# A change to a kernel

A Trainium2 kernel in Tile. Each change is traced through the code before it is run; then its result is given, and at the end why.

## The inputs

From the reference program:

~~~python
D_MODEL = 2048
BATCH = 1
SEQ = 256
DEPTH = 2
N_A = DEPTH // 2
N_B = DEPTH - N_A
A_QK_DIM = 128
A_V_DIM = 2 * A_QK_DIM
A_HEADS = D_MODEL // A_V_DIM
A_WIDTH = A_HEADS * A_V_DIM
B_HEAD_DIM = 128
B_HEADS = D_MODEL // B_HEAD_DIM
B_WIDTH = B_HEADS * B_HEAD_DIM
BLOCK = 128
NEG = -1e30
EPS = 1e-5
DN_ALPHA = (2.0 * DEPTH) ** 0.25
DN_BETA = (8.0 * DEPTH) ** -0.25
DEPTH_2 = 1
GRID_W = 64
CTX_LEN = 256
N_MIXERS = 2
S5_GROUP = 16
S5_GROUPS = D_MODEL // S5_GROUP
S5_STATE = 64
S5_DT_MIN = 0.001
S5_DT_MAX = 0.1
HG_HEADS = 16
HG_DK = D_MODEL // HG_HEADS
HG_DV = D_MODEL // HG_HEADS
HG_CHUNK = 32
MLP_HIDDEN = 4 * D_MODEL
NORM_EPS = 1e-6
_drawn_inputs = setup_inputs
def setup_inputs(seed=0):
    out = dict(first_inputs(seed))
    for name, value in second_inputs(seed + 1).items():
        if name != "x":
            out[name + "_2"] = value
    return out
def setup_inputs(seed=0):
    import zlib
    import numpy as np
    out = dict(_drawn_inputs(seed))
    spreads = {}
    factors = {'b_mod': 5.731,
     'a_lam_q1': 7.892,
     'a_lam_k1': 8.0,
     'a_lam_q2': 8.0,
     'a_lam_k2': 6.597,
     'a_subln_g': 25.873,
     'kv_b_mod': 8.0,
     'ctx_2': 83.456,
     'c_ctx_2': 158.848,
     'norm_mix_pre_2': 3.799,
     'norm_mix_post_2': 4.011,
     'norm_mlp_pre_2': 3.584,
     'norm_mlp_post_2': 4.133,
     's5_a_re_2': 200.0,
     's5_a_im_2': 3.732,
     's5_log_dt_2': 4.764,
     's5_b_re_2': 4.348,
     's5_b_im_2': 4.294,
     's5_c_re_2': 4.315,
     's5_c_im_2': 4.269}
    for name, (base, spread) in spreads.items():
        noise = np.random.default_rng([zlib.crc32(name.encode()), seed]).standard_normal(out[name].shape)
        drawn = base * np.exp(spread * noise) if base else spread * noise
        out[name] = __import__('jax').numpy.asarray(drawn.astype(out[name].dtype))
    for name, factor in factors.items():
        out[name] = (out[name] * factor).astype(out[name].dtype)
    return out
~~~

## The kernel

This version passes the check below. Parts that the changes do not touch are left out, as marked.

~~~python
import itertools
import math
import numpy as np
import concourse.bass as bass
import concourse.tile as tile
from concourse import mybir
from concourse.masks import make_identity
F32 = mybir.dt.float32
F32R = mybir.dt.float32r
I32 = mybir.dt.int32
AF = mybir.ActivationFunctionType
ALU = mybir.AluOpType
# ... lines 13 to 16 left out
T = 256
KT = 16
# ... lines 19 to 32 left out
for _i, _n in enumerate(
    ["c", "c2", "cc"] + [f"bm0_{s}" for s in range(3)] + [f"bm1_{s}" for s in range(3)]
    + [f"bkv_{s}" for s in range(2)] + [f"bm2_{s}" for s in range(6)]
    + ["lg0", "lg1", "lb0", "lb1", "mixpre", "mixpost", "mlppre", "mlppost"]):
    VEC[_n] = _i
NV = len(VEC)
def view(t, off, dims):
    return bass.AP(tensor=t.tensor, offset=t.offset + off,
                   ap=[list(t.ap[0])] + [list(d) for d in dims])
def bc(ap, n):
    return bass.AP(tensor=ap.tensor, offset=ap.offset, ap=[list(d) for d in ap.ap] + [[0, n]])
class K:
    def __init__(self, tc, I, O):
        self.tc, self.nc, self.I, self.O = tc, tc.nc, I, O
# ... lines 47 to 55 left out
    def _split(self):
# ... lines 57 to 59 left out
        raw = self.raw.tile([128, 2048], F32, name=f"w{j}", tag="raw")
        nc.sync.dma_start(raw, self.items[j])
        H, L = [], []
        for s in range(2):
            h = self.hl.tile([128, 8, 128], F32R, name=f"wh{j}_{s}", tag="H")
            l = self.hl.tile([128, 8, 128], F32R, name=f"wl{j}_{s}", tag="L")
            src = raw[:, s * 1024:(s + 1) * 1024].rearrange("p (k c) -> p k c", c=128)
            nc.scalar.copy(h, src)
            nc.vector.tensor_sub(l, src, h)
            H.append(h)
            L.append(l)
        self.ready[j] = (H, L)
# ... lines 72 to 79 left out
    def mm_t(self, a):
        H, L = self.weights()
        ps = self.pj.tile([128, T], F32, name="pj", tag="pj")
        for kt in range(KT):
            h, l = H[kt // 8][:, kt % 8], L[kt // 8][:, kt % 8]
# ... lines 85 to 89 left out
    def mm_n(self, a, half):
        H, L = self.weights()
        if half == 0:
            self.vps = self.pj.tile([128, 2, T], F32, name="pjv", tag="pj")
        ps = self.vps
        for i in range(2):
            s = slice(i * 128, i * 128 + 128)
            for k in range(8):
                aH, aL = a(8 * half + k)
                h = H[k // 4].rearrange("p a c -> p (a c)")[:, (k % 4) * T:(k % 4 + 1) * T]
                l = L[k // 4].rearrange("p a c -> p (a c)")[:, (k % 4) * T:(k % 4 + 1) * T]
                self.nc.tensor.matmul(ps[:, i], aH[:, s], h, start=half == 0 and i == 0 and k == 0, stop=False)
                self.nc.tensor.matmul(ps[:, i], aH[:, s], l, start=False, stop=False)
                self.nc.tensor.matmul(ps[:, i], aL[:, s], h, start=False,
                                      stop=half == 1 and i == 1 and k == 7)
        return ps
    def gemv(self, w, width, seg, c, outs, biases):
# ... lines 107 to 109 left out
        for half in range(2):
            c0 = seg * 2048 + half * 1024
            g = acc = None
            npe = 0
            for ch in range(8):
# ... lines 115 to 118 left out
                if eng == "pe" or nv == 2 or (ch == 7 and g is not None):
                    if g is None:
# ... lines 121 to 127 left out
                else:
                    for s in range(2):
                        cc = self.cv[c][:, ch * 2 + s:ch * 2 + s + 1]
                        if acc is None:
# ... lines 132 to 138 left out
            if g is not None:
                gs = self.t1.tile([128, 256], F32, name="gs", tag="t1")
                nc.scalar.copy(gs, g)
                for b in range(2):
                    nc.tensor.matmul(r[:, b], gs[:, b * 128:b * 128 + 128], self.sel,
                                     start=b == 0, stop=b == 1 and acc is None)
            if acc is not None:
                for kt in range(8):
                    nc.tensor.matmul(r[:, kt % 2, kt // 2, 0:1], acc[:, kt * 128:kt * 128 + 128], self.ones,
                                     start=g is None and kt == 0, stop=kt == 7)
# ... lines 149 to 155 stand in the diff
        next(gen)
        self.bgq.append((name, gen))
    def policy(self, *engines):
        self.pol = itertools.cycle(engines)
    def bg(self, n=1, eng=None):
        for _ in range(n):
            e = eng or next(self.pol)
            if e and self.bgq:
                try:
                    self.bgq[0][1].send(e)
                except StopIteration:
                    self.bgq.pop(0)
    def bg_finish(self, name, eng="pe"):
        while any(n == name for n, _ in self.bgq):
            self.bg(1, eng)
    def rsqrt(self, v):
# ... lines 172 to 176 left out
        for _ in range(3):
# ... lines 178 to 187 left out
    def colsum(self, ps, src, first, last):
        for i in range(2):
            self.nc.tensor.matmul(ps[:, i:i + 1], src[:, i * 128:i * 128 + 128], self.ones,
# ... lines 191 to 199 left out
    def layer_norm_stats(self, z):
# ... lines 201 to 205 left out
        for q in range(4):
            s = slice(4 * q, 4 * q + 4)
            nc.vector.tensor_add(z[:, s], z[:, s], mb[:, None, :].to_broadcast([128, 4, T]))
            sq = self.sq.tile([128, 4, T], F32, name="sq", tag="sq")
            nc.scalar.activation(sq, z[:, s], AF.Square)
            for j in range(4):
                self.colsum(ps, sq[:, j], q == 0 and j == 0, q == 3 and j == 3)
        return self.spread(self.rstd(ps, 1.0 / 2048, LN_EPS))
    def small_bg(self, out, a, b, c, d):
        nc = self.nc
        o1 = self.vt.tile([128, KT], F32, name=out + "s")
        nc.vector.scalar_tensor_tensor(o1, b, 1.0, a, op0=ADD, op1=MUL)
        if c is None:
            return o1, d
        o2 = self.vt.tile([128, KT], F32, name=out + "b")
        nc.vector.scalar_tensor_tensor(o2, b, 1.0, c, op0=ADD, op1=MUL)
        nc.vector.tensor_add(o2, o2, d)
        return o1, o2
    def affine_split(self, src, S, B, dst, rb=None):
        nc = self.nc
        for j in range(KT):
            s, b = S[:, j:j + 1], B[:, j:j + 1]
            u = self.tmp("u")
            if rb is None:
                nc.vector.tensor_scalar(u, src[:, j], s, None, op0=MUL)
            else:
                nc.vector.scalar_tensor_tensor(u, src[:, j], s, rb, op0=MUL, op1=MUL)
            aH, aL = dst(j)
            nc.scalar.activation(aH, u, AF.Identity, bias=b)
            nc.vector.scalar_tensor_tensor(aL, u, b, aH, op0=ADD, op1=SUB)
    def pair(self, name):
        H, L = self.act_tile(F32R, name + "H"), self.act_tile(F32R, name + "L")
        return lambda kt: (H[:, kt], L[:, kt])
# ... lines 239 to 251 left out
            nc.vector.tensor_scalar(n, w, -1.0, None, op0=ADD)
            nc.vector.tensor_mul(q, q, w)
            nc.vector.tensor_add(n, n, q)
        else:
            nc.vector.scalar_tensor_tensor(n, q, 1.0, w, op0=ADD, op1=MUL)
        return n
    def cmul(self, o, a, b, t):
# ... lines 259 to 268 stand in the diff
    def s5_compact(self):
        nc, v = self.nc, self.nc.vector
        scr = self.scr
        s = [scr[:, i] for i in range(32)]
        are, aim, ldt = s[0], s[1], s[2]
        t4 = [s[3], s[4], s[5], s[6]]
        dt = self.s5_exp(ldt, t4)
        x, th = s[7], s[8]
        v.tensor_mul(x, are, dt)
        v.tensor_mul(th, aim, dt)
# ... lines 279 to 286 left out
        nc.scalar.activation(s1, r, AF.Sin)
        nc.scalar.activation(s2, r, AF.Sin, scale=0.5)
        cm = s[14]
        v.scalar_tensor_tensor(cm, s2, -2.0, s2, op0=MUL, op1=MUL)
        dr, di = s[15], s[16]
        v.scalar_tensor_tensor(dr, cm, 1.0, em, op0=ADD, op1=MUL)
# ... lines 293 to 341 stand in the diff
            nc.scalar.copy(a[:, :, 1], cur[0])
# ... lines 343 to 349 stand in the diff
        v = self.nc.vector
        def rep(a):
            return bass.AP(tensor=a.tensor, offset=a.offset,
# ... lines 353 to 367 stand in the diff
            v.tensor_sub(wt[:, :, 0], f[0], f[1])
            self.s5_prod(t, bt[:, :, 0], bt[:, :, 1], lr, li, 1)
            v.tensor_add(wt[:, :, 1], f[0], f[1])
            nc.gpsimd.dma_start(self.d_b[b], wt.rearrange("p g r d x -> p g r (d x)")[:, :, :, 48:80])
            ws = self.s5p.tile([128, 8, 2, 128], F32, name="ws", tag="ws")
            for q in range(4):
                pt = self.m.tile([128, 4, 128], F32, name="wps", tag="m")
                for i in range(4):
                    gi, ri = q * 2 + i // 2, i % 2
                    nc.tensor.transpose(pt[:, i], wt[:, gi, ri].rearrange("p d x -> p (d x)"), self.idn)
                nc.scalar.copy(ws[:, 2 * q:2 * q + 2].rearrange("p g r x -> p (g r) x"), pt)
            nc.gpsimd.dma_start(self.d_w[b], ws.rearrange("p g r x -> p (g r x)"))
            yield
    def s5_outputs_table(self, W):
        nc, v = self.nc, self.nc.vector
# ... lines 383 to 399 stand in the diff
            nc.scalar.copy(vt[:, :, :, 144:160], cg[:, :, 1])
# ... lines 401 to 406 stand in the diff
            kk = self.m.tile([128, 4, 2, 64], F32, name="kps", tag="m")
            for i in range(4):
                for d in range(2):
                    for ri in range(2):
                        for g2 in range(2):
                            rows = slice(64 * g2, 64 * g2 + 64)
                            nc.tensor.matmul(kk[64 * g2:64 * g2 + 16, i, d], bb[rows, i, ri, 16 * d:16 * d + 16],
                                             vt[rows, i, ri, 96 * d:96 * d + 64], start=ri == 0, stop=ri == 1)
            for g2 in range(2):
                o = slice(64 * g2, 64 * g2 + 16)
                k2 = kk[o].rearrange("p g d (k h) -> p g d k h", h=16)
                nc.scalar.copy(z[o, :, 3:7], k2[:, :, 0])
                nc.scalar.copy(z[o, :, 0:3], k2[:, :, 1, 0:3])
                idb = self.idn[o, o]
                v.tensor_mul(dg[o], bc(self.dcol[o, 4 * hb:4 * hb + 4], 16),
# ... lines 422 to 439 stand in the diff
        o2 = self.m.tile([128, 8, 64], F32, name="o2", tag="m")
        for g in range(8):
            nc.tensor.transpose(o2[:, g], uc[:, g].rearrange("p a b -> p (a b)"), self.idn[:64, :64])
        nc.scalar.copy(dst, o2)
    def chunk_inputs(self, w, U, q, evac):
        nc = self.nc
        inc = [self.m.tile([128, 4, 2, 64], F32, name="inc", tag="m") for _ in range(2)]
        for i in range(4):
            gi = q * 4 + i
            for ri in range(2):
                for g2 in range(2):
                    for d in range(2):
                        rows = slice(64 * d, 64 * d + 64)
                        cols = slice(64 * g2, 64 * g2 + 64)
                        nc.tensor.matmul(inc[d][cols, i, ri], w[rows, gi, ri, cols], U(g2)[rows, gi],
# ... lines 455 to 457 left out
    def run(self):
        tc, nc, I = self.tc, self.nc, self.I
        from contextlib import ExitStack
        with ExitStack() as es:
# ... lines 462 to 465 left out
            self.d_m = dp.tile([8, 128, 512], F32, name="d_m")
            self.d_b = dp.tile([8, 128, 8, 2, 32], F32, name="d_b")
            self.d_lv = dp.tile([8, 128, 128], F32, name="d_lv")
            self.d_pw = dp.tile([128, 12, 256], F32, name="d_pw")
            self.cp = pool("consts", 1)
            self.vt = pool("vecs", 1)
            self.sm = pool("small", 6)
            self.raw = pool("raw", 4)
            self.t1 = pool("t1", 5)
            self.ga = pool("ga", 1)
            self.sq = pool("sq", 1)
            self.pj = pool("pj", 3, space=PSUM)
            self.m = pool("m", 5, space=PSUM)
# ... lines 479 to 487 stand in the diff
            self.mk = [mod(f"mk_{i}") for i in range(2)]
            self.m2 = [mod(f"m2_{i}") for i in range(6)]
# ... lines 490 to 505 stand in the diff
            items += [I["kv_k"][j] for j in range(16)] + [I["kv_v"][j] for j in range(16)]
            items += [I["b_in"][h + 16 * i] for h in range(16) for i in range(2)]
            items += [I["b_out"][j] for j in range(16)]
            self.n_l1 = len(items)
            items += [I["glu"][j + 16 * i] for j in range(16) for i in range(2)]
            self.n_s5 = len(items)
            for q in range(4):
                items += [I["mlp_in"][q * 16 + j] for j in range(16)]
                items += [I["mlp_out"][q, j] for j in range(16)]
# ... lines 515 to 520 stand in the diff
            with tc.tile_pool(name="kv", bufs=32) as self.kv, tc.tile_pool(name="act1", bufs=3) as self.act, \
                    tc.tile_pool(name="hl1", bufs=6) as self.hl:
                self.layer1()
            with tc.tile_pool(name="s5s", bufs=2) as self.sp, tc.tile_pool(name="s5u", bufs=1) as self.up, \
                    tc.tile_pool(name="hl2", bufs=4) as self.hl:
                self.s5_mix()
            with tc.tile_pool(name="act3", bufs=5) as self.act, tc.tile_pool(name="hl3", bufs=6) as self.hl:
                self.mlp()
    def V(self, n):
        i = VEC[n] * KT
        return self.vecs[:, i:i + KT]
    def consts(self):
        nc, I = self.nc, self.I
        cp = self.cp
        self.vecs = cp.tile([128, NV * KT], F32, name="vecs")
        nc.sync.dma_start(self.vecs, I["vecs"])
        lam = cp.tile([128, 6], F32, name="lam")
        nc.sync.dma_start(lam, I["lam"])
        self.subg = cp.tile([128, 2], F32, name="subg")
        self.dcol = cp.tile([128, 64], F32, name="dcol")
        nc.sync.dma_start(self.dcol, I["s5d"])
        self.bf = cp.tile([16, 1], F32, name="bf")
        nc.sync.dma_start(self.bf, I["bf"])
# ... lines 544 to 552 left out
        cs = cp.tile([128, 3 * KT], F32, name="csilu")
        nc.scalar.activation(th, self.vecs[:, 0:3 * KT], AF.Tanh, scale=0.5)
        nc.vector.scalar_tensor_tensor(cs, th, 1.0, self.vecs[:, 0:3 * KT], op0=ADD, op1=MUL)
        nc.vector.tensor_scalar(cs, cs, 0.5, None, op0=MUL)
        for i, n in enumerate(("c", "c2", "cc")):
            self.cv[n] = cs[:, i * KT:(i + 1) * KT]
        for n in ("c", "c2"):
# ... lines 560 to 562 left out
            if n == "c2":
# ... lines 564 to 577 left out
        self.dm = cp.tile([128, 384], F32, name="dm")
        ji = self.sq.tile([128, 384], I32, name="ji", tag="sq")
        nc.gpsimd.iota(ji[:, 0:128], pattern=[[1, 128]], base=0, channel_multiplier=-1)
        nc.gpsimd.iota(ji[:, 128:384], pattern=[[1, 256]], base=-128, channel_multiplier=-1)
        nc.vector.tensor_copy(self.dm, ji)
        fut = self.ga.tile([128, 384], F32, name="fut", tag="gacc")
        nc.vector.tensor_scalar(fut, self.dm, 0.5, -1e30, op0=ALU.is_gt, op1=MUL)
        nc.vector.tensor_add(self.dm, self.dm, fut)
    def a_order(self):
        o = []
        for h in range(8):
            for base in (16, 0, 32, 48):
                o += [base + 2 * h, base + 2 * h + 1]
# ... lines 591 to 607 stand in the diff
        m0 = self.m0
        s1 = self.vt.tile([128, KT], F32, name="s1_0")
        nc.vector.tensor_scalar(s1, m0[1], 1.0, None, op0=ADD)
        self.upto(self.n_l0)
        self.prefetch(2)
        h_ = self.pair("h")
        self.affine_split(self.x, s1, m0[0], h_)
# ... lines 615 to 624 left out
        def scores(h, i):
            slope = 2.0 ** (-8.0 * (h + 1) / 8)
            n = 128 * (i + 1)
            ps = self.m.tile([128, 2, n], F32, name="sc", tag="m")
# ... lines 629 to 632 left out
            for c in range(2):
                nc.vector.scalar_tensor_tensor(pp[:, c], self.dm[:, off:off + n], slope, ps[:, c], op0=MUL, op1=ADD)
# ... lines 635 to 645 left out
        def trans():
# ... lines 647 to 650 left out
            nc.scalar.copy(aT, ps)
        def pv():
            ps = self.m.tile([128, 2, T], F32, name="pv", tag="m")
            for e in range(2):
                es = slice(e * 128, e * 128 + 128)
# ... lines 656 to 658 left out
            nc.scalar.copy(o, ps)
# ... lines 660 to 670 left out
        def gate(h):
            rb = self.spread(st["r"])
            for e in range(2):
                j = 2 * h + e
                f = self.tmp("of")
                nc.vector.tensor_mul(f, o[:, e], rb)
                aH, aL = o_(j)
                nc.scalar.copy(aH, f)
                nc.vector.tensor_sub(aL, f, aH)
# ... lines 680 to 687 stand in the diff
                ps = self.mm_t(h_)
                if i == 0 and prev is not None:
                    trans()
                nc.scalar.copy(kT[:, i], ps)
                step()
            if prev is not None:
                pv()
            for i in range(2):
                ps = self.mm_t(h_)
                nc.scalar.mul(qT[:, i], ps, QS)
                if prev is not None:
# ... lines 699 to 703 left out
                step()
            for i in range(2):
                ps = self.mm_n(h_, i)
                if i:
                    nc.scalar.copy(v, ps)
                scores(h, i)
                step()
            for i in range(2):
# ... lines 712 to 715 left out
                step()
# ... lines 717 to 722 left out
        self.bg_finish("m0_2")
        self.out_norm(o_, m0[2])
    def out_norm(self, o_, gate):
# ... lines 726 to 728 left out
        for j in range(KT):
# ... lines 730 to 735 left out
            self.bg()
        self.colsum(self.zsum, z[:, KT - 1], False, True)
    def layer1(self):
        nc, V = self.nc, self.V
        z = self.x
        for i in (1, 0):
            self.bg_finish(f"mk_{i}")
        self.upto(self.n_l1)
        self.prefetch(2)
        S, B = self.small_bg("lk", V("lg0"), self.mk[1], V("lb0"), self.mk[0])
# ... lines 746 to 749 left out
        nc.gpsimd.dma_start(wz, self.I["wz"])
        wzH = self.t1.tile([128, KT, 16], F32R, name="wzH", tag="t1")
        wzL = self.t1.tile([128, KT, 16], F32R, name="wzL", tag="t1")
        nc.scalar.copy(wzH, wz)
# ... lines 754 to 760 left out
        for j in range(KT):
            nc.vector.scalar_tensor_tensor(z[:, j], z[:, j], V("lg0")[:, j:j + 1], rb, op0=MUL, op1=MUL)
            nc.scalar.activation(z[:, j], z[:, j], AF.Identity, bias=V("lb0")[:, j:j + 1])
# ... lines 764 to 773 left out
        nc.vector.tensor_tensor_scan(F, self.ones[:16].to_broadcast([16, T]), fa, 0.0, op0=MUL, op1=ADD)
        nid = self.cp.tile([16, 16], F32, name="nid")
        nc.vector.tensor_scalar(nid, self.idn[:16, :16], -1.0, None, op0=MUL)
        fp = self.m.tile([128, 2, 16], F32, name="fp", tag="m")
        for i in range(2):
            nc.tensor.transpose(fp[:, i], F[:, i * 128:i * 128 + 128], self.idn[:16, :16])
# ... lines 780 to 787 stand in the diff
                t = self.kv.tile([128, T], F32, name=f"k{j}", tag="kv")
                nc.scalar.copy(t, ps)
                kT.append(t)
            else:
                ps = self.mm_n(k_, j % 2)
                if j % 2:
                    for h in range(2):
# ... lines 795 to 808 stand in the diff
        nc.vector.tensor_scalar(s1, self.m1[1], 1.0, None, op0=ADD)
        h_ = self.pair("h1")
        self.affine_split(self.x, s1, self.m1[0], h_)
        mask = self.dm
        nc.vector.tensor_scalar(mask, mask, -1e29, -1e30, op0=ALU.is_lt, op1=MUL)
        ws = self.ga.tile([128, 1280], F32, name="ws1", tag="ws1")
# ... lines 815 to 818 left out
        def scores(h):
# ... lines 820 to 827 left out
            for i in range(2):
                r = slice(128 * i, 256 * i + 128)
# ... lines 830 to 834 left out
            for i in range(2):
                r = slice(128 * i, 256 * i + 128)
                nc.vector.tensor_scalar(a[:, r], a[:, r], r2[:, i:i + 1], None, op0=MUL)
        def trans():
# ... lines 839 to 841 left out
            nc.scalar.copy(aT, ps)
        def pv(h):
            ps = self.m.tile([128, T], F32, name="pv1", tag="m")
            nc.tensor.matmul(ps[:, 0:128], v[h][:, 0], aT[:, 0:128], start=True, stop=True)
            nc.tensor.matmul(ps[:, 128:256], v[h][:, 0], aT[:, 128:256], start=True, stop=False)
            nc.tensor.matmul(ps[:, 128:256], v[h][:, 1], aT[:, 256:384], start=False, stop=True)
            f = self.tmp("of1")
            nc.vector.scalar_tensor_tensor(f, ps, 0.5, sg, op0=MUL, op1=MUL)
            aH = self.kv.tile([128, T], F32R, name=f"oH{h}", tag="kv")
            aL = self.kv.tile([128, T], F32R, name=f"oL{h}", tag="kv")
# ... lines 852 to 866 stand in the diff
            t = self.tmp("tg1")
            nc.scalar.activation(t, ps, AF.Tanh, scale=0.5)
# ... lines 869 to 878 stand in the diff
        self.bg_finish("m1_2")
        self.out_norm(lambda kt: o[kt], self.m1[2])
        rb = self.layer_norm_stats(z)
        ps = self.m.tile([128, 2], F32, name="rs1", tag="m")
        for j in range(KT):
            nc.vector.scalar_tensor_tensor(z[:, j], z[:, j], V("lg1")[:, j:j + 1], rb, op0=MUL, op1=MUL)
            nc.scalar.activation(z[:, j], z[:, j], AF.Identity, bias=V("lb1")[:, j:j + 1])
            sq = self.tmp("xsq")
            nc.scalar.activation(sq, z[:, j], AF.Square)
            self.colsum(ps, sq, j == 0, j == KT - 1)
        self.rb = self.spread(self.rstd(ps, 1.0 / 2048, RMS_EPS))
    def ctx_states(self, S, B):
        nc, v = self.nc, self.nc.vector
        sx = self.act.tile([128, 4096], F32, name="ctx_ws", tag="act")
        U = sx[:, 0:1024].rearrange("p (g a c) -> p g a c", g=2, a=8)
        inc = sx[:, 1024:2048].rearrange("p (g r c) -> p g r c", r=2, c=64)
        t1, t2 = sx[:, 2048:2560], sx[:, 2560:3072]
        pw = sx[:, 3072:3456].rearrange("p (l b c) -> p l b c", l=6, b=2)
        flat = inc.rearrange("p g r c -> p (g r) c")
        for b in range(8):
            w = self.raw.tile([128, 8, 2, 128], F32, name="wc", tag="raw")
            nc.sync.dma_start(w.rearrange("p g r x -> p (g r x)"), self.d_w[b])
            nc.gpsimd.dma_start(pw.rearrange("p l b c -> p (l b) c"), self.d_pw[:, :, 32 * b:32 * b + 32])
            for g2 in range(2):
                j = 8 * g2 + b
                u = self.tmp("uc_u")
                nc.gpsimd.dma_start(u, self.I["ctx"][:, j])
                v.scalar_tensor_tensor(u, u, S[:, j:j + 1], self.rbc, op0=MUL, op1=MUL)
                nc.scalar.activation(u, u, AF.Identity, bias=B[:, j:j + 1])
                self.to_chunks(u, U[:, g2])
            yield
            for q in range(2):
                def evac(d, ps):
                    dst = inc.rearrange("p (g d) r c -> p g d r c", d=2)[:, :, d]
                    nc.scalar.copy(dst, ps if d == 0 else view(ps, 63, [[128, 4], [64, 2], [-1, 64]]))
                self.chunk_inputs(w, lambda g2: U[:, g2], q, evac)
                n = 64
                rows = slice(16 * q, 16 * q + 16)
                for lev in range(6):
                    n //= 2
                    A, Bm = bc(pw[:, lev, 0, rows], n), bc(pw[:, lev, 1, rows], n)
                    x1 = t1[:, 0:16 * n].rearrange("p (g c) -> p g c", c=n)
                    x2 = t2[:, 0:16 * n].rearrange("p (g c) -> p g c", c=n)
                    v.tensor_mul(x1, flat[:, :, 0:2 * n:2], A)
                    v.tensor_mul(x2.rearrange("p (g r) c -> p g r c", r=2),
                                 view(inc, 64, [[128, 8], [-64, 2], [2, n]]),
                                 Bm.rearrange("p (g r) c -> p g r c", r=2))
                    v.tensor_add(x1, x1, flat[:, :, 1:2 * n:2])
                    v.tensor_add(flat[:, :, 0:n], x1, x2)
                g = 8 * b + 4 * q
                v.tensor_copy(self.s0[:, g:g + 4].rearrange("p g d r -> p (g d) r"), inc[:, :, :, 0])
                yield
    def s5_mix(self):
        nc, V = self.nc, self.V
        v = nc.vector
        x, rb = self.x, self.rb
        S = [self.sp.tile([128, 32, 2, 2, 64], F32, name=f"S{i}", tag="S") for i in range(2)]
        U = self.up.tile([128, 128, 64], F32, name="U")
        S1, B1 = self.small_bg("p1", V("mixpre"), self.m2[1], None, self.m2[0])
        self.policy("pe")
        st = self.ga.tile([128, 8, 128], F32, name="scan_t", tag="ws1")
        nc.gpsimd.dma_start(st[:, 4:8].rearrange("p a b -> p (a b)").rearrange("p (b c) -> p b c", b=2),
                            self.d_pw[:, 0:2])
        A = st[:, 4:6].rearrange("p a b -> p (a b)").rearrange("p (g d r) -> p g d r", d=2, r=2)
        Bm = st[:, 6:8].rearrange("p a b -> p (a b)").rearrange("p (g d r) -> p g d r", d=2, r=2)
        for hf in range(2):
            for j in [4 * hf + i for i in range(4)] + [8 + 4 * hf + i for i in range(4)]:
# ... lines 946 to 952 stand in the diff
                for q in range(2):
                    gi = 8 * (b - 4 * hf) + 4 * q
                    def evac(d, ps):
                        if d == 0:
                            nc.scalar.copy(S[hf][:, gi:gi + 4, 0, :, 1:64], ps[:, :, :, 0:63])
                        else:
                            nc.scalar.copy(S[hf][:, gi:gi + 4, 1, :, 0:63], ps[:, :, :, 1:64])
                    self.chunk_inputs(w, lambda g2: U[:, 64 * g2 + 8 * b:64 * g2 + 8 * b + 8], q, evac)
            nc.scalar.copy(S[hf][:, :, 0, :, 0], self.s0[:, 32 * hf:32 * hf + 32, 0])
            nc.scalar.copy(S[hf][:, :, 1, :, 63], self.s0[:, 32 * hf:32 * hf + 32, 1])
        def state(hf, c, swap=False):
            dims = [[256, 32], [128 + 63 - 2 * c, 2], [-64 if swap else 64, 2]]
            return view(S[hf], c + (64 if swap else 0), dims)
# ... lines 966 to 971 left out
        for group in order:
            gs = [(hf, c, slice(32 * hf, 32 * hf + 32)) for hf, c in group]
# ... lines 974 to 980 left out
        self.bg(24)
        zR = [None, None]
        z_ = lambda kt: (zR[kt % 8 // 4][:, kt // 8, kt % 4, 0], zR[kt % 8 // 4][:, kt // 8, kt % 4, 1])
        for hf in range(2):
            zz = []
            for b in range(4 * hf, 4 * hf + 4):
# ... lines 987 to 989 left out
                nc.sync.dma_start(mt.rearrange("p a b -> p (a b)"), self.d_m[b])
                y = self.m.tile([128, 4, 8, 16], F32, name="y5", tag="m")
                for i in range(8):
                    gi = 8 * b + i
                    gl = gi - 32 * hf
                    for k in range(5):
                        for g2 in range(2):
                            rows = slice(64 * g2, 64 * g2 + 64)
                            o = y[rows, :, i]
                            if k == 0:
                                l, r = U[rows, 64 * g2 + gi], mt[rows, i]
# ... lines 1001 to 1004 left out
                y2 = self.sq.tile([128, 4, 8, 16], F32, name="y2", tag="sq")
                z = self.hl.tile([128, 4, 8, 16], F32, name="zz", tag="H")
# ... lines 1007 to 1011 left out
                zz.append(z)
            zR[hf] = self.zp(hf)
            for b in range(4 * hf, 4 * hf + 4):
                for g2 in range(2):
                    rows = slice(64 * g2, 64 * g2 + 64)
                    zt = self.m.tile([128, 64, 4], F32, name="zt", tag="m")
                    for t in range(4):
                        nc.tensor.transpose(zt[:, :, t], zz[b - 4 * hf][rows, t].rearrange("p g h -> p (g h)"),
                                            self.idn[rows, rows])
                    ztf = zt.rearrange("p c t -> p (c t)")
                    aH, aL = z_(8 * g2 + b)
# ... lines 1023 to 1025 left out
        self.policy("pe", None)
        y = U.rearrange("p g c -> p (g c)")[:, 0:4096].rearrange("p (j t) -> p j t", j=KT)
        ss = self.m.tile([128, 2], F32, name="ys", tag="m")
        pend = None
        for j in range(KT):
            pa = self.mm_t(z_)
            af = self.tmp("ga")
            nc.scalar.copy(af, pa)
            self.bg()
            pg = self.mm_t(z_)
            if pend is not None:
# ... lines 1037 to 1040 left out
            sq = self.tmp("ysq")
            nc.scalar.activation(sq, y[:, j], AF.Square)
            pend = sq
            self.bg()
        self.colsum(ss, pend, False, True)
        for i in (2, 4, 3):
            self.bg_finish(f"m2_{i}")
        rb = self.spread(self.rstd(ss, 0.25 / 2048, RMS_EPS))
        gs = self.vt.tile([128, KT], F32, name="gs1")
        v.scalar_tensor_tensor(gs, self.m2[2], 0.5, V("mixpost"), op0=MUL, op1=MUL)
        ss2 = self.m.tile([128, 2], F32, name="ys2", tag="m")
        for j in range(KT):
            v.scalar_tensor_tensor(y[:, j], y[:, j], gs[:, j:j + 1], rb, op0=MUL, op1=MUL)
            v.tensor_add(x[:, j], x[:, j], y[:, j])
            sq = self.tmp("ysq")
            nc.scalar.activation(sq, x[:, j], AF.Square)
            self.colsum(ss2, sq, j == 0, j == KT - 1)
# ... lines 1058 to 1060 left out
    def mlp(self):
        nc, V = self.nc, self.V
# ... lines 1063 to 1066 left out
        S2, B2 = self.small_bg("p2", V("mlppre"), self.m2[4], None, self.m2[3])
# ... lines 1068 to 1072 left out
        self.policy("dve", None, None)
        pend = None
        for q in range(4):
            for j in range(KT):
# ... lines 1077 to 1082 left out
                nc.scalar.copy(aH, f)
                v.tensor_sub(aL, f, aH)
                self.bg()
            for j in range(KT):
                ps = self.mm_t(d_)
                if q == 0:
                    nc.scalar.copy(acc[:, j], ps)
                else:
                    v.tensor_add(acc[:, j], acc[:, j], ps)
                if q == 3:
                    if pend is not None:
                        self.colsum(ss3, pend, j == 1, False)
                    sq = self.tmp("msq")
                    nc.scalar.activation(sq, acc[:, j], AF.Square)
                    pend = sq
                self.bg()
        self.colsum(ss3, pend, False, True)
        self.bg_finish("m2_5")
        rb = self.spread(self.rstd(ss3, 1.0 / 2048, RMS_EPS))
        gs2 = self.vt.tile([128, KT], F32, name="gs2")
        v.tensor_mul(gs2, self.m2[5], V("mlppost"))
# ... lines 1104 to 1108 left out
    def rms_rb(self, x, eps):
        ps = self.m.tile([128, 2], F32, name="rs", tag="m")
        for q in range(4):
            sq = self.sq.tile([128, 4, T], F32, name="sq", tag="sq")
            self.nc.scalar.activation(sq, x[:, 4 * q:4 * q + 4], AF.Square)
            for j in range(4):
                self.colsum(ps, sq[:, j], q == 0 and j == 0, q == 3 and j == 3)
# ... lines 1116 to 1128 left out
def _layout(i):
    a = {n: np.asarray(v) for n, v in i.items() if not n.startswith("hg_")}
    o = {}
    v = {"c": a["c"][0], "c2": a["c_2"][0], "cc": a["c_ctx_2"]}
    for s in range(3):
        v[f"bm0_{s}"] = a["b_mod"][0, s * 2048:(s + 1) * 2048]
        v[f"bm1_{s}"] = a["b_mod"][1, s * 2048:(s + 1) * 2048]
    for s in range(2):
        v[f"bkv_{s}"] = a["kv_b_mod"][s * 2048:(s + 1) * 2048]
        v[f"lg{s}"] = a["ln_g"][s]
        v[f"lb{s}"] = a["ln_b"][s]
    for s in range(6):
        v[f"bm2_{s}"] = a["b_mod_2"][0, s * 2048:(s + 1) * 2048]
    v["mixpre"], v["mixpost"] = a["norm_mix_pre_2"][0], a["norm_mix_post_2"][0]
# ... lines 1143 to 1152 left out
    o["ctx"] = _tr(a["ctx_2"][0])
# ... lines 1154 to 1172 left out
    o["s5b"] = np.stack([gb(a["s5_b_re_2"][0]), gb(a["s5_b_im_2"][0])], axis=2)
    o["s5c"] = np.stack([gc(a["s5_c_re_2"][0]), gc(a["s5_c_im_2"][0])], axis=2)
# ... lines 1175 to 1191 left out
~~~

## The check

Each version is built for the chip and then run in the instruction-level simulator with its race detector on. The run must end, and the outputs must be finite and agree with the reference within bounds. A version can fail by a data race, a semaphore race, a deadlock, NaN or inf, wrong values, a read of memory that it has not written, or a refusal by the build. The simulator fills memory that was never written with NaN and refuses most reads of bytes that still belong to an earlier tile. Tile gives a tile its slot at its first write; tiles of one tag take their slots in the order in which the code first writes them, while other ready work may be reordered; a deadlock over slots is found when the kernel is built. The race detector takes semaphore waits and drains, with what follows from them, as order. Queue order serves between TensorE's matmuls and transposes, except in the row-tile case below; on another engine it does not order a compute instruction's write after an earlier compute instruction's read, whatever the distance. It also counts as data races, when nothing orders them, two engines on one PSUM bank and 32-partition quadrant, reads included; two matmuls from different row tiles of one tiling mode into one bank and quadrant; and two Pool instructions in which different Q7 cores both read or both write the same 16 partitions, the cores being counted from each operand's start partition. A wait on an engine's compute instruction covers its earlier compute instructions. Most reads of SBUF or PSUM bytes last written under another tensor's name are refused, padding included.

## Change 1, to the kernel above

~~~diff
--- before.py
+++ after.py
@@ -149,7 +149,7 @@
             for i in range(nv):
                 for b in range(2):
                     nc.vector.tensor_add(view(outs[i], half * 8 + b, [[2, 4]]), r[:, b, :, i],
-                                         view(biases[i], half * 8 + b, [[2, 4]]))
+                                         view(self.V(biases[i]), half * 8 + b, [[2, 4]]))
             if half == 0:
                 eng = yield
     def bg_add(self, name, gen):
@@ -259,10 +259,10 @@
         v = self.nc.vector
         v.tensor_mul(t[0], a[0], b[0])
         v.tensor_mul(t[1], a[1], b[1])
+        v.tensor_mul(t[2], a[0], b[1])
+        v.tensor_mul(t[3], a[1], b[0])
         v.tensor_sub(o[0], t[0], t[1])
-        v.tensor_mul(t[0], a[0], b[1])
-        v.tensor_mul(t[1], a[1], b[0])
-        v.tensor_add(o[1], t[0], t[1])
+        v.tensor_add(o[1], t[2], t[3])
     def s5_load(self):
         self.scr = self.act.tile([128, 32, 128], F32, name="scr", tag="act")
         self.nc.sync.dma_start(self.scr[:, 0:3], self.I["s5a"])
@@ -293,49 +293,51 @@
         v.tensor_add(dr, dr, cm)
         v.scalar_tensor_tensor(di, em, 1.0, s1, op0=ADD, op1=MUL)
         den = s[17]
-        ta, tb = s[18], s[19]
+        sc4 = (s[3], s[4], s[5], s[18])
+        ta, tb, t2, t3 = sc4
         v.tensor_mul(ta, are, are)
         v.tensor_mul(tb, aim, aim)
+        v.tensor_mul(t2, dr, are)
         v.tensor_add(den, ta, tb)
+        v.tensor_mul(t3, di, aim)
         v.reciprocal(den, den)
-        v.tensor_mul(ta, dr, are)
-        v.tensor_mul(tb, di, aim)
-        v.tensor_add(ta, ta, tb)
-        v.tensor_mul(s[20], ta, den)
         v.tensor_mul(ta, di, are)
         v.tensor_mul(tb, dr, aim)
+        v.tensor_add(t2, t2, t3)
         v.tensor_sub(ta, ta, tb)
+        v.tensor_mul(s[20], t2, den)
         v.tensor_mul(s[21], ta, den)
         l1 = (s[22], di)
         v.tensor_scalar(s[22], dr, 1.0, None, op0=ADD)
         l2, l3, l4 = (s[23], s[24]), (s[25], s[26]), (s[27], s[28])
         w0 = (s[20], s[21])
-        self.cmul(l2, l1, l1, (ta, tb))
-        self.cmul(l3, l2, l1, (ta, tb))
-        self.cmul(l4, l2, l2, (ta, tb))
+        self.cmul(l2, l1, l1, sc4)
         lw = self.act.tile([128, 2, 64, 2, 4], F32, name="lw", tag="act")
+        self.cmul(l3, l2, l1, sc4)
+        for kk, l in ((0, None), (1, l1), (2, l2), (3, l3)):
+            cur = w0
+            if kk:
+                cur = (s[17 + 2 * (kk % 2)], s[29 + kk % 2])
+                self.cmul(cur, w0, l, sc4)
+            for i in range(2):
+                src = cur[i].rearrange("p (g d) -> p g d", d=2)
+                nc.scalar.copy(lw[:, i, :, 0, 3 - kk], src[:, :, 0])
+                nc.scalar.copy(lw[:, i, :, 1, kk], src[:, :, 1])
+        self.cmul(l4, l2, l2, sc4)
+        self.lw, self.pows = lw, (l1, l2, l3, l4)
+    def s5_powers(self):
+        nc = self.nc
+        s = [self.scr[:, i] for i in range(32)]
         lv = self.act.tile([128, 8, 2, 8, 2, 4], F32, name="lv", tag="act")
-        wk = (s[29], s[30])
-        for kk, l in ((0, None), (1, l1), (2, l2), (3, l3), (4, l4)):
-            if kk == 0:
-                cur = w0
-            elif kk < 4:
-                self.cmul(wk, w0, l, (ta, tb))
-                cur = wk
+        for kk, l in enumerate(self.pows):
             for i in range(2):
-                if kk < 4:
-                    src = cur[i].rearrange("p (g d) -> p g d", d=2)
-                    nc.scalar.copy(lw[:, i, :, 0, 3 - kk], src[:, :, 0])
-                    nc.scalar.copy(lw[:, i, :, 1, kk], src[:, :, 1])
-                if kk:
-                    src = l[i].rearrange("p (b g d) -> p b g d", d=2, g=8)
-                    nc.scalar.copy(lv[:, :, i, :, 0, kk - 1], src[:, :, :, 0])
-                    nc.scalar.copy(lv[:, :, i, :, 1, 4 - kk], src[:, :, :, 1])
-        self.lw = lw
+                src = l[i].rearrange("p (b g d) -> p b g d", d=2, g=8)
+                nc.scalar.copy(lv[:, :, i, :, 0, kk], src[:, :, :, 0])
+                nc.scalar.copy(lv[:, :, i, :, 1, 3 - kk], src[:, :, :, 1])
         for b in range(8):
             nc.gpsimd.dma_start(self.d_lv[b], lv[:, b].rearrange("p i g d s -> p (i g d s)"))
         pw = self.act.tile([128, 6, 2, 128, 2], F32, name="pw", tag="act")
-        cur, nxt = l4, (s[29], s[30])
+        cur, nxt = self.pows[3], (s[29], s[30])
         for lev in range(6):
             a, b = pw[:, lev, 0], pw[:, lev, 1]
             nc.scalar.copy(a[:, :, 0], cur[0])
@@ -343,7 +345,7 @@
             nc.scalar.mul(b[:, :, 0], cur[1], -1.0)
             nc.scalar.copy(b[:, :, 1], cur[1])
             if lev < 5:
-                self.cmul(nxt, cur, cur, (ta, tb))
+                self.cmul(nxt, cur, cur, [s[i] for i in (3, 4, 5, 18)])
                 cur, nxt = nxt, cur
         nc.gpsimd.dma_start(self.d_pw, pw.rearrange("p a b c d -> p (a b) (c d)"))
     def s5_prod(self, t, xr, xi, lr, li, part):
@@ -353,15 +355,14 @@
                            ap=[list(a.ap[0]), list(a.ap[1]), [0, 4], list(a.ap[2])])
         v.tensor_mul(t[0], rep(xr), bc(li if part else lr, 16))
         v.tensor_mul(t[1], rep(xi), bc(lr if part else li, 16))
-    def s5_inputs_table(self):
+    def s5_inputs_table(self, bts):
         nc, v = self.nc, self.nc.vector
         tt = self.act.tile([128, 2, 16, 4, 16], F32, name="s5t", tag="act")
         t = [tt[:, i] for i in range(2)]
         f = [x.rearrange("p (g d) s h -> p g d (s h)", d=2) for x in t]
         for b in range(8):
             gd = slice(16 * b, 16 * b + 16)
-            bt = self.s5p.tile([128, 16, 2, 16], F32, name="s5b", tag="s5b")
-            nc.gpsimd.dma_start(bt, self.I["s5b"][:, gd])
+            bt = bts[:, gd]
             wt = self.s5p.tile([128, 8, 2, 2, 64], F32, name="wt", tag="wt")
             lr, li = [self.lw[:, i].rearrange("p g d s -> p (g d) s")[:, gd] for i in range(2)]
             self.s5_prod(t, bt[:, :, 0], bt[:, :, 1], lr, li, 0)
@@ -383,17 +384,23 @@
         t = [W[:, i * 512:i * 512 + 512].rearrange("p (a s h) -> p a s h", s=4, h=16) for i in range(2)]
         f = [x.rearrange("p (g d) s h -> p g (d s h)", d=2) for x in t]
         vt = W[:, 1024:2304].rearrange("p (g r x) -> p g r x", g=4, r=2)
-        c = W[:, 2304:2560].rearrange("p (a r h) -> p a r h", r=2, h=16)
-        l = W[:, 2560:2624].rearrange("p (i a s) -> p i a s", i=2, s=4)
-        bb = W[:, 2624:2880].rearrange("p (g r x) -> p g r x", g=4, r=2)
-        z = W[:, 2880:3328].rearrange("p (g k h) -> p g k h", g=4, k=7)
-        dg = W[:, 3328:3392].rearrange("p (g h) -> p g h", g=4)
+        cs, ls, bs = [], [], []
+        for i in range(2):
+            o = 2304 + 576 * i
+            cs.append(W[:, o:o + 256].rearrange("p (a r h) -> p a r h", r=2, h=16))
+            ls.append(W[:, o + 256:o + 320].rearrange("p (i a s) -> p i a s", i=2, s=4))
+            bs.append(W[:, o + 320:o + 576].rearrange("p (g r x) -> p g r x", g=4, r=2))
+        z = W[:, 3456:3904].rearrange("p (g k h) -> p g k h", g=4, k=7)
+        dg = W[:, 3904:3968].rearrange("p (g h) -> p g h", g=4)
+        def load(hb):
+            b, q = hb // 2, hb % 2
+            nc.sync.dma_start(cs[q], self.I["s5c"][:, 8 * hb:8 * hb + 8])
+            nc.sync.dma_start(ls[q], self.d_lv[b].rearrange("p (i a s) -> p i a s", i=2, s=4)[:, :, 8 * q:8 * q + 8])
+            nc.sync.dma_start(bs[q], self.d_b[b, :, 4 * q:4 * q + 4])
+        load(0)
         for hb in range(16):
             b, q = hb // 2, hb % 2
-            gd = slice(8 * hb, 8 * hb + 8)
-            nc.gpsimd.dma_start(c, self.I["s5c"][:, gd])
-            nc.gpsimd.dma_start(l, self.d_lv[b].rearrange("p (i a s) -> p i a s", i=2, s=4)[:, :, 8 * q:8 * q + 8])
-            nc.gpsimd.dma_start(bb, self.d_b[b, :, 4 * q:4 * q + 4])
+            c, l, bb = cs[q], ls[q], bs[q]
             nc.scalar.mul(c[:, :, 1], c[:, :, 1], -1.0)
             cg = c.rearrange("p (g d) r h -> p g d r h", d=2)
             nc.scalar.copy(vt[:, :, :, 0:16], cg[:, :, 0])
@@ -401,6 +408,8 @@
             self.s5_prod(t, c[:, :, 0], c[:, :, 1], l[:, 0], l[:, 1], 0)
             v.tensor_add(vt[:, :, 0, 16:144], f[0], f[1])
             yield
+            if hb < 15:
+                load(hb + 1)
             self.s5_prod(t, c[:, :, 0], c[:, :, 1], l[:, 0], l[:, 1], 1)
             v.tensor_sub(vt[:, :, 1, 16:144], f[1], f[0])
             nc.gpsimd.dma_start(self.d_v[b, :, 4 * q:4 * q + 4], vt[:, :, :, 16:144])
@@ -422,18 +431,19 @@
                              bass.AP(tensor=idb.tensor, offset=idb.offset, ap=[list(idb.ap[0]), [0, 4], [1, 16]]))
                 v.tensor_add(dg[o], dg[o], k2[:, :, 1, 3])
                 v.tensor_add(z[o, :, 3], z[o, :, 3], dg[o])
+                zz = z[o]
+                dm = self.d_m[b, 64 * g2:64 * g2 + 64, 256 * q:256 * q + 256]
                 for tau in range(4):
-                    r = 64 * g2 + 16 * tau
-                    nc.gpsimd.dma_start(
-                        self.d_m[b, r:r + 16].rearrange("p (g x) -> p g x", g=8)[:, 4 * q:4 * q + 4],
-                        z[o, :, 3 - tau:7 - tau].rearrange("p g t h -> p g (t h)"))
+                    nc.gpsimd.dma_start(dm[16 * tau:16 * tau + 16].rearrange("p (g x) -> p g x", g=4),
+                                        zz[:, :, 3 - tau:7 - tau].rearrange("p g t h -> p g (t h)"))
             yield
-    def to_chunks(self, u, dst):
+    def to_chunks(self, u, dst, uc=None):
         nc = self.nc
         o1 = self.m.tile([64, 8, 4, 16], F32, name="o1", tag="m")
         for tau in range(4):
             nc.tensor.transpose(o1[:, :, tau], u.rearrange("p (c t) -> p t c", t=4)[:, tau], self.idn)
-        uc = self.sq.tile([64, 8, 2, 64], F32, name="uc", tag="sq")
+        if uc is None:
+            uc = self.sq.tile([64, 8, 2, 64], F32, name="uc", tag="sq")
         src = o1.rearrange("p g t h -> p g (t h)")
         nc.scalar.copy(uc, bass.AP(tensor=src.tensor, offset=src.offset,
                                    ap=[list(src.ap[0]), list(src.ap[1]), [0, 2], list(src.ap[2])]))
@@ -479,9 +489,7 @@
             xr = pool("xres", 1)
             es.enter_context(tc.manual_schedule())
             self.bgq = []
-            self.consts()
             self.x = xr.tile([128, KT, T], F32, name="xres")
-            V = self.V
             mod = lambda n: self.vt.tile([128, KT], F32, name=n)
             self.m0 = [mod(f"m0_{i}") for i in range(3)]
             self.m1 = [mod(f"m1_{i}") for i in range(3)]
@@ -490,16 +498,16 @@
             self.mc = [mod(f"mc_{i}") for i in range(2)]
             w0, w1, wk, w2 = I["w_mod0"], I["w_mod1"], I["w_kvmod"], I["w_mod2"]
             for i in (1, 0, 2):
-                self.bg_add(f"m0_{i}", self.gemv(w0, 6144, i, "c", [self.m0[i]], [V(f"bm0_{i}")]))
+                self.bg_add(f"m0_{i}", self.gemv(w0, 6144, i, "c", [self.m0[i]], [f"bm0_{i}"]))
             for i in (1, 0):
-                self.bg_add(f"mk_{i}", self.gemv(wk, 4096, i, "c", [self.mk[i]], [V(f"bkv_{i}")]))
+                self.bg_add(f"mk_{i}", self.gemv(wk, 4096, i, "c", [self.mk[i]], [f"bkv_{i}"]))
             for i in (1, 0):
                 self.bg_add(f"mc_{i}", self.gemv(w2, 12288, i, "c2", [self.m2[i], self.mc[i]],
-                                                 [V(f"bm2_{i}"), V(f"bm2_{i}")]))
+                                                 [f"bm2_{i}", f"bm2_{i}"]))
             for i in (1, 0, 2):
-                self.bg_add(f"m1_{i}", self.gemv(w1, 6144, i, "c", [self.m1[i]], [V(f"bm1_{i}")]))
+                self.bg_add(f"m1_{i}", self.gemv(w1, 6144, i, "c", [self.m1[i]], [f"bm1_{i}"]))
             for i in (2, 4, 3, 5):
-                self.bg_add(f"m2_{i}", self.gemv(w2, 12288, i, "c2", [self.m2[i]], [V(f"bm2_{i}")]))
+                self.bg_add(f"m2_{i}", self.gemv(w2, 12288, i, "c2", [self.m2[i]], [f"bm2_{i}"]))
             items = [I["a_v"][j - 32] if 32 <= j < 48 else I["a_in"][j] for j in self.a_order()]
             items += [I["a_out"][j] for j in range(16)]
             self.n_l0 = len(items)
@@ -515,6 +523,8 @@
             self.n_all = len(items)
             self.stream_init(items)
             with tc.tile_pool(name="act0", bufs=5) as self.act, tc.tile_pool(name="s5p", bufs=2) as self.s5p:
+                self.s5_load()
+                self.consts()
                 self.startup()
             with tc.tile_pool(name="act", bufs=5) as self.act, tc.tile_pool(name="hl0", bufs=6) as self.hl:
                 self.layer0()
@@ -591,17 +601,20 @@
         return o
     def startup(self):
         nc, I = self.nc, self.I
-        self.s5_load()
         self.policy("pe")
+        bt = self.act.tile([128, 128, 2, 16], F32, name="s5b", tag="act")
+        nc.scalar.dma_start(bt, I["s5b"])
         self.bg(4)
         self.s5_compact()
         cx = self.act_tile(name="cx")
-        nc.gpsimd.dma_start(cx, I["ctx"])
+        nc.scalar.dma_start(cx, I["ctx"])
+        nc.scalar.dma_start(self.x, I["x"])
+        for b, _ in enumerate(self.s5_inputs_table(bt)):
+            self.bg(4)
+            if b == 5:
+                self.s5_powers()
         rb = self.rms_rb(cx, RMS_EPS)
         nc.scalar.copy(self.rbc, rb)
-        nc.gpsimd.dma_start(self.x, I["x"])
-        for _ in self.s5_inputs_table():
-            self.bg(4)
         self.bg_finish("m0_0")
     def layer0(self):
         nc, V = self.nc, self.V
@@ -680,8 +693,9 @@
         def step():
             if oo[1] is None and next(gen, 0) == 0:
                 oo[1] = self.act.tile([128, 2, 8, T], F32R, name="o2", tag="act")
+                self.policy("dve", "pe", "dve", None)
             self.bg()
-        self.policy("dve", "pe", None)
+        self.policy("pe")
         prev = None
         for h in range(8):
             for i in range(2):
@@ -780,8 +794,17 @@
         FT = self.cp.tile([128, 2, 16], F32, name="FT")
         nc.vector.tensor_copy(FT, fp)
         kT, v = [], []
-        self.policy("pe", "pe", None)
-        ctx = None
+        self.policy("pe")
+        ctx = []
+        def start_ctx():
+            Sc, Bc = self.small_bg("sc", V("mixpre"), self.mc[1], None, self.mc[0])
+            ctx.append(self.ctx_states(Sc, Bc))
+        def step():
+            if not ctx and all(n not in ("mc_0", "mc_1") for n, _ in self.bgq):
+                start_ctx()
+            if ctx:
+                next(ctx[0], None)
+            self.bg()
         for j in range(32):
             if j < 16:
                 ps = self.mm_t(k_)
@@ -795,14 +818,7 @@
                         t = self.kv.tile([128, 2, 128], F32, name=f"v{j - 17 + h}", tag="kv")
                         nc.scalar.copy(t, ps[:, :, h * 128:h * 128 + 128])
                         v.append(t)
-            if ctx is None and all(n not in ("mc_0", "mc_1") for n, _ in self.bgq):
-                Sc, Bc = self.small_bg("sc", V("mixpre"), self.mc[1], None, self.mc[0])
-                ctx = self.ctx_states(Sc, Bc)
-            if ctx is not None:
-                next(ctx, None)
-            self.bg()
-        for i in (1, 0):
-            self.bg_finish(f"mc_{i}")
+            step()
         for i in (1, 0):
             self.bg_finish(f"m1_{i}")
         s1 = self.vt.tile([128, KT], F32, name="s1_1")
@@ -852,15 +868,13 @@
             nc.scalar.copy(aH, f)
             nc.vector.tensor_sub(aL, f, aH)
             o.append((aH, aL))
-        self.policy("pe", "dve", None)
+        self.policy("pe")
         for h in range(16):
             ps = self.mm_t(h_)
             nc.scalar.mul(qT, ps, QS)
             if h:
                 trans()
-            if ctx is not None:
-                next(ctx, None)
-            self.bg()
+            step()
             ps = self.mm_t(h_)
             if h:
                 pv(h - 1)
@@ -869,10 +883,9 @@
             nc.vector.scalar_tensor_tensor(sg, t, 1.0, ps, op0=ADD, op1=MUL)
             scores(h)
             self.bg()
-        if ctx is None:
-            Sc, Bc = self.small_bg("sc", V("mixpre"), self.mc[1], None, self.mc[0])
-            ctx = self.ctx_states(Sc, Bc)
-        for _ in ctx:
+        if not ctx:
+            start_ctx()
+        for _ in ctx[0]:
             pass
         trans()
         pv(15)
@@ -946,7 +959,8 @@
                 u = self.tmp("u5")
                 v.scalar_tensor_tensor(u, x[:, j], S1[:, j:j + 1], rb, op0=MUL, op1=MUL)
                 nc.scalar.activation(u, u, AF.Identity, bias=B1[:, j:j + 1])
-                self.to_chunks(u, U[:, 8 * j:8 * j + 8])
+                uc = self.hl.tile([64, 8, 2, 64], F32, name="uc2", tag="H")
+                self.to_chunks(u, U[:, 8 * j:8 * j + 8], uc)
             for b in range(4 * hf, 4 * hf + 4):
                 w = self.raw.tile([128, 8, 2, 128], F32, name="wl", tag="raw")
                 nc.sync.dma_start(w.rearrange("p g r x -> p (g r x)"), self.d_w[b])
~~~

### Trace

**1. The hunks, in order.**
- `gemv`: the bias is now a name, resolved through `self.V(...)` when it is used.
- `cmul`: four scratch slices instead of two.
- `s5_compact`: new scratch `sc4 = (s[3], s[4], s[5], s[18])`. `cur` rotates over s[19]/s[30] and s[17]/s[29]. `lw` is filled here.
- `s5_powers`: new. It holds `lv`, `pw`, `d_lv` and `d_pw`.
- `s5_inputs_table`: reads one whole `bt` of tag "act" instead of eight "s5b" tiles.
- Outputs table: `cs`, `ls`, `bs` are doubled inside W, loads go on the sync queue, and `d_m` is addressed through `dm`.
- `to_chunks`: optional `uc`. `s5_mix` passes one of tag "H".
- `run`: `consts()` moves into the act0 block, after `s5_load()`.
- `startup`: `bt`, `cx` and x load on the scalar queue, powers run after trip b = 5, and `rms_rb(cx)` comes last.
- `layer0`: policies change.
- `layer1`: `ctx` becomes a list, `step()` and `start_ctx()` are added, and `bg_finish("mc_*")` is dropped.

**2. Late bias.** Could `self.V` be called before `self.vecs` exists? `bg_add` only does `next(gen)`, up to the first `yield`. The `tensor_add` that uses the bias stands after the chunk loop. `consts()` precedes `startup()`, where the first `self.bg(4)` stands. Lines 107 to 109 are left out, but the bias strings need nothing there. The printed use comes after `self.vecs` is written.

**3. cmul and s5_compact slices.** `t[0..3]` are a0b0, a1b1, a0b1 and a1b0, so o[0] = t0 - t1 and o[1] = t2 + t3. That is the old result.
- The `sc4` slices are s3, s4, s5 and s18. The first three belonged to `t4`, whose printed use is `s5_exp`. If `dt` lies there, its last printed readers are `x` and `th`, already done.
- After `reciprocal(den)`, `ta` and `tb` become di·are and dr·aim, while t2 holds dr·are + di·aim. Hence s[20] = t2·den and s[21] = (di·are - dr·aim)·den, as before.
- kk = 1 puts `cur` in (s19, s30), kk = 2 in (s17, s29), kk = 3 in (s19, s30). None collides with l1 (22, 16), l2 (23, 24), l3 (25, 26), l4 (27, 28) or w0 (20, 21).
- den in s17 is dead by kk = 2. The reuse at kk = 3 is after ACT reads that Tile tracks.

**4. lv indices.** Old kk = 1..4 wrote `kk - 1` and `4 - kk`. New kk = 0..3 writes `kk` and `3 - kk` from `pows[kk]`. They are equal.

**5. Outputs table.** The offsets are 2304 + 576 = 2880 and 2880 + 576 = 3456. z takes 448 columns to 3904 and dg takes 64 to 3968, within a 4096-column tile. `load(hb+1)` fills the set of the other parity. At hb = 0 it fills set 1. At hb = 14 it fills set 1 for 15, and hb = 15 loads nothing. The previous readers of that set are earlier in the code, and Tile adds their waits. For `dm`, columns 256q to 256q + 256 with g = 4 and x = 64 are the old groups 4q to 4q + 3. This matches.

**6. Slots of tag "act" in act0.** The pool has `bufs=5`. First writes in the code's order are:
1. `scr` in `s5_load`
2. `bt` by `nc.scalar.dma_start(bt, ...)`
3. `lw` in `s5_compact`
4. `cx` from `act_tile`, whose body is left out; `self.act` is the pool that it serves
5. `tt` (`s5t`) at b = 0 of the table
6. `lv` in `s5_powers`, after b = 5
7. `pw`

What is free when `lv` is first written?
- `scr` is read by `s5_powers` itself through `self.pows`, and then by the `pw` copies.
- `bt` is read again at b = 6 and 7 (`bts[:, gd]`).
- `lw` is read again at b = 6 and 7.
- `tt` is written and read again at b = 6 and 7.
- `cx` has its only reader in `rms_rb(cx, RMS_EPS)`, after the loop.

Five tiles are live on five slots, so the sixth has none in code order. The old order was scr, lw, lv, pw, cx, s5t. There `lv` and `pw` came third and fourth, and the sixth tile found `lv` or `scr` already past its last use.

**7. Can later work free a slot first?** The first write of `lv` is `nc.scalar.copy(lv[:, :, i, :, 0, kk], ...)` on ACT. Its slot can come from `cx`, whose readers are ACT `Square` activations later in the code. It can also come from `bt`, `lw` or `tt`, whose last readers are the DVE products and sums of b = 7.

Follow DVE in code order. `s5_powers` first emits `cmul(nxt, cur, cur, ...)` for lev = 0, writing s29/s30. The cmul for lev = 1 writes s27/s28. These are read by the ACT copies of `lv` (kk = 3) and of `pw` at lev = 0. Those copies stand behind the `lv` allocation, so DVE stops at the lev = 1 cmul. The b = 6 and b = 7 work stands behind it.

The cycle in code order is: `lv` slot, b = 7 reads on DVE, lev = 1 cmul, ACT copies into `lv` and `pw`, `lv` slot. Through `cx` it is shorter, since ACT must pass the `lv` copy before it reaches `Square`. The Trainium skill calls the ACT and DVE queues strict FIFO, so once emitted in that order nothing overtakes.

**8. Could reordering avoid it?** By data alone, b = 6 and 7 do not need `lv`, and neither does `rms_rb`. A scheduler free to hoist them ahead of the `lv` copy would free a slot. The kernel runs under `es.enter_context(tc.manual_schedule())`, and its body interleaves `trans`, `pv`, `step` and `bg` by hand, which points to code order being kept. How that mode treats a blocked allocation is not printed. This is the one open point of the finding.

**9. The "H" tag in s5_mix.** `uc2` is [64, 8, 2, 64] F32, 4096 bytes per partition, equal to an H tile's 8·128·4. Each `uc2` dies at the transposes of its own `to_chunks` call. With 4 slots the sequence rotates, before the `zz` tiles of the same tag are made.

**10. layer1.** The queue order is mc_1, mc_0, m1_1, m1_0, m1_2. `bg_finish("m1_1")` therefore drains the mc entries first, and the dropped `bg_finish("mc_*")` loses nothing. If `ctx` is empty after the 32 trips, the `step()` at h = 0 starts it. The act1 tiles are then kH, kL, h1H, h1L and ctx_ws on three slots. k_ is dead by then, so h1L and ctx_ws get its two slots. This one closes, unlike step 6.

**11. DMA queues.** `bt`, `cx` and x are plain F32 loads on the scalar queue, with no cast or accumulate. The Trainium skill allows plain transfers there. Their completion waits are Tile's.

**12. Weighing.** The arithmetic, offsets and queues hold. The decisive place is the first write of `lv`: five live tiles on five slots, with every release later in the code and tied back to the blocked copies. The forecast is a deadlock over slots found at build. The remaining doubt is whether the scheduler may hoist b = 6 and 7 or the `cx` reads past it.

Verdict before the run: it deadlocks (chance of passing: 21 in 100).

### Result

The version deadlocked.

~~~text
DeadlockException: Deadlock detected!
Tile lv_794 (needed by I-795, InstTensorCopy from kernel.py::335) is waiting for a slot of tag 'act' of pool 'act0' (bufs=5); all of that tag's slots are held by cx_322, lw_275, s5b_170, s5t_325, scr_118.
Tile graw_990 (needed by I-991, InstDMACopy from kernel.py::116) is waiting for a slot of tag 'raw' of pool 'raw' (bufs=4); all of that tag's slots are held by graw_909, graw_919, graw_929, graw_939.
If the tiles on a line above must be live at the same time, raise bufs= for their tag or give some of them another tag.
  line 1201, in kernel: with tile.TileContext(nc) as tc:
~~~

## Trying a fix

Steps 6 and 7 found it: `lv_794` waits in 'act0' (bufs=5) on scr_118, s5b_170, lw_275, cx_322 and s5t_325. The `graw_990` line likely follows from it. `if b == 5:` set it off. The powers must follow trip 7, because `pw` also needs a slot.

~~~diff
--- before.py
+++ after.py
@@ -612,5 +612,5 @@
         for b, _ in enumerate(self.s5_inputs_table(bt)):
             self.bg(4)
-            if b == 5:
+            if b == 7:
                 self.s5_powers()
         rb = self.rms_rb(cx, RMS_EPS)
~~~

The yield of trip 7 stands after the last reads of `bt`, `lw` and `tt`, so three slots can be released by earlier code. `lv` and `pw` take two; `scr` and `cx` keep theirs, and the live count stays within five. The `d_lv` and `d_pw` writes still precede their readers. The remaining risk is a fault that the early deadlock hid, such as slots of tag "H" under `uc2`, or a race in a later block. Chance of passing: 82 in 100.

The patched version passed the check.

The run confirms the placement: the deadlock is gone and the check passes; the patched version was not run on a chip. The patch cures the fault. It gives up the powers' place between trips 5 and 6. "must follow trip 7" is too strong, even with the tags and `bufs=5` kept, and its reason does not hold. The last read of `lv`, the `d_lv` transfers, stands before the first write of `pw`, so `pw` can take the slot of `lv`. By the same count, one slot freed before `lv` would do, for instance with the reads of `cx` in `rms_rb` placed ahead of the powers; that was not run. The message itself names another place, a larger `bufs=` or another tag. The likely link to `graw_990` was not tested alone.

## Why change 1 failed

The deciding rule comes from the message together with the stated first-write order and `tc.manual_schedule()`, which keeps each engine to the code's order: a tile waits until a slot of its tag is released, and in that order each release here stands behind the waiting tile. The kernel before the change wrote `lv` third and `pw` fourth, ahead of `cx` and `s5t`, so these tiles never met five live ones. The change also moved the `s5b` data from tiles of its own tag to one long-lived tile of tag "act", which is one of the five that the message names.

On a chip. The build stops while the instructions are being ordered, so no program exists and nothing reaches a chip.

The trace in hindsight. The forecast was right. Steps 6 and 7 decided it. Step 8's open doubt, whether trips b = 6 and 7 or the reads of `cx` could be hoisted, is settled: nothing freed a slot for `lv`. The trace did not foresee the second waiting tile, `graw_990`. Step 5 leaned on the unprinted size of `W`, and step 10 on the left-out lines that create `k_`; the patched version leaves both places as they are and passes.

To carry over. When a change adds a tile to a tag, or moves a tile's first write or last use within one, list the tag's tiles in first-write order and count, at each first write, the new tile and those that later code still uses, against `bufs`.
